# A change to a kernel

A Trainium2 kernel in raw Bass for eight cores. Each change is traced through the code before it is run; then its result is given, and at the end why.

## The inputs

From the reference program:

~~~python
D_MODEL = 1024
BATCH = 4
SEQ = 4096
DEPTH = 1
GRID_W = 64
HEAD_DIM = 64
D_ATTN = D_MODEL // 2
N_Q_HEADS = D_ATTN // HEAD_DIM
N_KV_HEADS = 2
Q_PER_KV = N_Q_HEADS // N_KV_HEADS
D_KV = N_KV_HEADS * HEAD_DIM
Q_BLOCK = 128
ROPE_THETA = 10000.0
AXIS_DIM = HEAD_DIM // 2
N_FREQ = AXIS_DIM // 2
D_LRU = D_MODEL // 2
LRU_BLOCKS = 8
LRU_BLOCK_W = D_LRU // LRU_BLOCKS
LRU_C = 8.0
CONV_W = 4
CONV_PAD = (2, 1)
N_DIR = 2
D_MIX = D_ATTN + D_LRU
D_IN = D_ATTN + 2 * D_KV + 2 * D_LRU
D_FF = 4 * D_MODEL
D_PLE = 256
NORM_EPS = 1e-6
def setup_inputs(seed: int = 0) -> dict:
    key = jax.random.key(seed)
    ks = jax.random.split(key, 24)
    f32 = jnp.float32
    nrm = lambda k, shape, s: jax.random.normal(k, shape, f32) * s
    gain = lambda k, shape: 1.0 + 0.02 * jax.random.normal(k, shape, f32)
    u = jax.random.uniform(ks[12], (DEPTH, N_DIR, D_LRU), f32, 0.9, 0.999)
    a0 = u ** (1.0 / LRU_C)
    lam = jnp.log(a0) - jnp.log1p(-a0)
    return {
        "x": nrm(ks[0], (BATCH, SEQ, D_MODEL), 1.0),
        "p": nrm(ks[1], (DEPTH, BATCH, SEQ, D_PLE), 1.0),
        "mix_norm": gain(ks[2], (DEPTH, D_MODEL)),
        "w_in": nrm(ks[3], (DEPTH, D_MODEL, D_IN), D_MODEL ** -0.5),
        "q_norm": gain(ks[4], (DEPTH, HEAD_DIM)),
        "k_norm": gain(ks[5], (DEPTH, HEAD_DIM)),
        "conv_w": nrm(ks[6], (DEPTH, CONV_W, D_LRU), CONV_W ** -0.5),
        "conv_b": nrm(ks[7], (DEPTH, D_LRU), 0.01),
        "lru_wa": nrm(ks[8], (DEPTH, N_DIR, LRU_BLOCKS, LRU_BLOCK_W, LRU_BLOCK_W), LRU_BLOCK_W ** -0.5),
        "lru_ba": nrm(ks[9], (DEPTH, N_DIR, D_LRU), 0.01),
        "lru_wx": nrm(ks[10], (DEPTH, N_DIR, LRU_BLOCKS, LRU_BLOCK_W, LRU_BLOCK_W), LRU_BLOCK_W ** -0.5),
        "lru_bx": nrm(ks[11], (DEPTH, N_DIR, D_LRU), 0.01),
        "lru_lambda": lam,
        "attn_out_norm": gain(ks[13], (DEPTH, D_ATTN)),
        "lru_out_norm": gain(ks[14], (DEPTH, D_LRU)),
        "w_out": nrm(ks[15], (DEPTH, D_MIX, D_MODEL), D_MIX ** -0.5),
        "mlp_norm": gain(ks[16], (DEPTH, D_MODEL)),
        "w_up": nrm(ks[17], (DEPTH, D_MODEL, D_FF), D_MODEL ** -0.5),
        "w_down": nrm(ks[18], (DEPTH, D_FF, D_MODEL), D_FF ** -0.5),
        "ple_norm": gain(ks[19], (DEPTH, D_MODEL)),
        "w_ple_gate": nrm(ks[20], (DEPTH, D_MODEL, D_MODEL), D_MODEL ** -0.5),
        "w_ple_proj": nrm(ks[21], (DEPTH, D_PLE, D_MODEL), D_PLE ** -0.5),
        "final_norm": gain(ks[22], (D_MODEL,)),
    }
~~~

## The kernel

This version passes the check below. Parts that the changes do not touch are left out, as marked.

~~~python
import numpy as np
import concourse.bass as bass
import concourse.mybir as mybir
from concourse.bass_utils import run_bass_kernel_spmd
F32 = mybir.dt.float32
BF16 = mybir.dt.bfloat16
ALU = mybir.AluOpType
AF = mybir.ActivationFunctionType
AX = mybir.AxisListType
D = 1024
S_FULL = 4096
TOK = 2048
D_IN = 1792
D_FF = 4096
EPS = 1e-6
N_CORES = 8
SCALE = 64 ** -0.5
TABLES = {"ln": "natural_log_exp_and_others", "tanh": "exp_and_others", "gelu": "gelu_and_others", "sqrt": "sqrt_and_others"}
P_MIX, P_MLP, P_PLE, P_CONV, P_CONVB, P_LBA, P_LBX, P_LAM, P_AG, P_LG, P_FG = 0, 8, 16, 24, 44, 48, 56, 64, 72, 76, 80
M_NB, M_TMP, M_THI, M_TLO, M_HBA, M_HBX, M_HCL = 16, 17, 24, 44, 64, 72, 80
class T:
    def __init__(self, nc, name, ncols, dt, at):
        self.ap = nc.alloc_sbuf_tensor_at(name, [128, ncols], dt, offset=at)[:, :]
        self.pstep = self.ap.ap[0][0]
        self.ncols = ncols
    def v(self, off, dims, p0=0, np_=128):
        return bass.AP(self.ap.tensor, self.ap.offset + p0 * self.pstep + off,
                       [[self.pstep, np_]] + [list(d) for d in dims])
    def c(self, lo, hi, p0=0, np_=128):
        return self.v(lo, [[1, hi - lo]], p0, np_)
    def full(self):
        return self.c(0, self.ncols)
    def rev(self, off, n):
        return self.v(off + n - 1, [[-1, n]])
class Place:
    def __init__(self, nc, at, end):
        self.nc, self.at, self.end = nc, at, end
    def take(self, name, ncols, dt):
        t = T(self.nc, name, ncols, dt, self.at)
        self.at += (ncols * (4 if dt == F32 else 2) + 63) // 64 * 64
        assert self.at <= self.end, (name, self.at, self.end)
        return t
class Count:
    def __init__(self, sem):
        self.sem, self.n = sem, 0
    def on(self, inst):
        inst.then_inc(self.sem, 1)
        self.n += 1
        return self.n
NIT = 512
GATES = [(cc_, 1, 3 - j_) if j_ < 4 else (cc_, 0, j_ - 4) for cc_ in range(4) for j_ in range(6)]
CONV_OF = [4 * cc_ + j_ if j_ < 4 else 4 * cc_ + 7 - j_ for cc_ in range(4) for j_ in range(6)]
N_SET = 6
ROOTS = 4
STEPS = [("conv", 0), ("conv", 1)]
for g_ in range(24):
    STEPS += [("gate", g_, 0), ("gate", g_, 1)]
    c_ = {0: 4 * (g_ // 6) + 3 if g_ >= 6 else 2, 1: 3 if g_ < 6 else None, 2: 4 * (g_ // 6) + 4, 3: 4 * (g_ // 6) + 5,
          5: 4 * (g_ // 6) + 6}.get(g_ % 6)
    if c_ is not None and c_ < 16:
        STEPS.append(("conv", c_))
STEP = {s_: k_ for k_, s_ in enumerate(STEPS)}
PAIR_OF = [(4, 0, 2, 6)[k_ % 4] for k_ in range(len(STEPS))]
def tail_units(tb):
    us = [("assq", tb), ("gap", 4.3)]
    us += [("out", tb, d) for d in range(8)]
    us += [("gap", 1.5)]
    us += [("up", tb, j) for j in range(4)] + [("hssq", tb, 0)] + [("up", tb, j) for j in range(4, 32)]
    us += [("down", tb, d, part) for d in range(8) for part in range(4)]
    us += [("gap", 3.0), ("hssq", tb, 1), ("pgate", tb, 0)]
    for d in range(1, 8):
        us += [("pgate", tb, d), ("proj", tb, d - 1)]
    us += [("proj", tb, 7), ("gap", 2.5), ("hssq", tb, 2)]
    return us
COST = {"lssq": 2.0, "assq": 0.86, "out": 1.72, "hssq": 1.72, "up": 1.72, "down": 1.72, "pgate": 1.72, "proj": 0.43}
def added(tb, k):
    return tb < 2 or (tb == 2 and k == 0)
def squares_until(tb, k):
    return sum(1 if added(t_, k) else 8 for t_ in range(tb + 1))
EMPTIES = {"lssq": "a", "assq": "a", "out": "d", "hssq": "a", "up": "a", "down": "d", "pgate": "d", "proj": "d", "qp": "d", "qt": "d"}
# ... lines 81 to 87 stand in the diff
    tot_, sum_ = sum(costs_), 0.0
    for u_, c_ in zip(us_, costs_):
# ... lines 90 to 98 stand in the diff
N_DOWN = sum(1 for u_ in REST if u_[0] == "down")
LAST = (REST[:4] + FOURTH[:1] + REST[4:N_DOWN] + FOURTH[1:5] + REST[N_DOWN:-1] + FOURTH[5:9] + REST[-1:] + FOURTH[9:])
BESIDE = {u_ for s_ in SLOTS for u_ in s_}
UNITS = [u_ for s_ in SLOTS for u_ in s_] + LAST
USE, EMPTIED, BANK, USE_BEFORE = {}, [], [], []
for i_, u_ in enumerate(UNITS):
    if u_[0] in EMPTIES:
        if u_[0] in ("down", "qp") and u_[-1]:
            USE[u_] = USE[u_[:-1] + (0,)]
            continue
        USE[u_] = k_ = len(EMPTIED)
        e_ = EMPTIES[u_[0]]
        EMPTIED.append((e_, 1 + sum(1 for x_, _ in EMPTIED if x_ == e_)))
        if i_ < len(UNITS) - len(LAST):
            BANK.append(6 + k_ % 2)
        else:
            BANK.append((6, 7, 0, 1, 2, 3)[k_ % 6])
        USE_BEFORE.append(max([j_ for j_ in range(k_) if BANK[j_] == BANK[k_]] + [-1]))
ROOT = {u_: i_ + 1 for i_, u_ in enumerate(u_ for u_ in UNITS if u_[0] in ("assq", "hssq"))}
def piece_of(u):
    at = {"out": 0, "up": 2, "down": 10, "pgate": 18}
    if u[0] not in at:
        return None
    return 20 * u[1] + at[u[0]] + (u[2] if u[0] == "down" else u[2] // 4)
PIECES = []
LAST_USE = {}
for u_ in UNITS:
    if piece_of(u_) is not None:
        if piece_of(u_) not in PIECES:
            PIECES.append(piece_of(u_))
        LAST_USE[piece_of(u_)] = USE[u_]
N_RING = 3
RING = {p_: (i_ % N_RING, i_ // N_RING + 1) for i_, p_ in enumerate(PIECES)}
def build_program():
    nc = bass.Bass("TRN2", target_bir_lowering=False)
    def din(name, shape):
        return nc.dram_tensor(name, list(shape), F32, kind="ExternalInput").ap()
    xT_d = din("xT", [D, S_FULL])
    pT_d = din("pT", [256, TOK])
    w_in = din("w_in", [D, D_IN])
    ropeC = din("ropeC", [S_FULL, 64])
    ropeS = din("ropeS", [S_FULL, 64])
    gqk = din("gqk", [1, 256])
    prm_d = din("prm", [128, 96])
    wbd_d = din("wbd", [16 * 128, 128])
    wst_d = din("wst", [20 * 128, 4096])
    w_proj = din("w_proj", [128, 2048])
    out_d = nc.dram_tensor("out", [D, TOK], F32, kind="ExternalOutput").ap()
    wqb_d = nc.dram_tensor("wqb", [128, 4096], BF16).ap()
    xb_d = nc.dram_tensor("xb", [3 * 128, 4096], BF16).ap()
    wbf_d = nc.dram_tensor("wbf", [20 * 128, 4096], BF16).ap()
    w_in_v = w_in.rearrange("(c p) n -> p c n", p=128)
    xT_v = xT_d.rearrange("(c p) n -> p c n", p=128)
    out_v = out_d.rearrange("(c p) n -> p c n", p=128)
    END = 229344
    K = Place(nc, 16512, END)
    identf = K.take("identf", 128, F32)
    identb = K.take("identb", 128, BF16)
    ones = K.take("ones", 128, BF16)
    onef = K.take("onef", 16, F32)
    prm = K.take("prm", 96, F32)
    gq = K.take("gq", 256, F32)
    misc = K.take("misc", 96, F32)
    thb = K.take("thb", 20, BF16)
    colQ = K.take("colQ", 16, F32)
    KT = [K.take(f"KT{i}", 512, BF16) for i in range(8)]
    VX = [K.take(f"VX{i}", 4 * 192, BF16) for i in range(8)]
    QT = [K.take(f"QT{i}", 4 * 512, BF16) for i in range(4)]
    WP = K.take("WP", 2048, BF16)
# ... lines 168 to 193 left out
    qnb = [A.take(f"qn{k}", 640, F32) for k in range(2)]
    t2b = [A.take(f"t2{k}", 640, F32) for k in range(2)]
    qrb = [A.take(f"qr{k}", 640, BF16) for k in range(2)] + [T(nc, "qr2", 640, BF16, dn_at)]
# ... lines 197 to 215 left out
    for i in range(N_SET):
# ... lines 217 to 219 left out
        LA.append(at_.take(f"la{i}", 1024, F32))
        LI.append(at_.take(f"li{i}", 1024, F32))
# ... lines 222 to 224 left out
    HB = C.take("HB", 2048, F32)
# ... lines 226 to 258 left out
    psf = nc.alloc_psum_tensor("ps", [128, 4096], F32)[:, :]
    psb = psf.bitcast(BF16)
    def PS(bank, off, dims, p0=0, np_=128):
        st = psf.ap[0][0]
        return bass.AP(psf.tensor, psf.offset + p0 * st + bank * 512 + off, [[st, np_]] + [list(d) for d in dims])
    def PSB(bank, off, dims, p0=0, np_=128):
# ... lines 265 to 285 left out
    s_fp, s_fa, s_fd = sem("s_fp"), sem("s_fa"), sem("s_fd")
# ... lines 287 to 308 left out
    with nc.Block() as block:
        @block.sync
        def _(e):
# ... lines 312 to 362 left out
            e.wait_ge(s_fp, USE["qt", 15] + 1)
            x_load(0)
            for n, w in enumerate(PIECES):
# ... lines 366 to 384 left out
        def _(e):
# ... lines 386 to 413 left out
            def rotate(t):
                blk, i, k = t // 4, t % 4, t % 2
                o, sl = with_q(blk), blk % 2
                sq_, qn, t2, qr = sqb[k], qnb[k], t2b[k], qrb[t % 3]
# ... lines 418 to 422 left out
                if o:
                    e.tensor_tensor(out=t2.v(0, [[256, 2], [32, 8], [1, 32]]), in0=qn.v(256, [[-256, 2], [32, 8], [1, 32]]),
                                    in1=GSq[sl].v(i * 64, [[32, 2], [0, 8], [1, 32]]), op=ALU.mult)
                q.on(e.tensor_tensor(out=t2.v(512, [[64, 2], [32, 2], [1, 32]]), in0=qn.v(576, [[-64, 2], [32, 2], [1, 32]]),
# ... lines 427 to 431 left out
                if o:
                    e.tensor_tensor(out=qr.v(0, [[32, 2], [64, 8], [1, 32]]), in0=sq_.v(0, [[256, 2], [32, 8], [1, 32]]),
                                    in1=t2.v(0, [[256, 2], [32, 8], [1, 32]]), op=ALU.add)
                e.tensor_tensor(out=qr.v(512, [[32, 2], [64, 2], [1, 32]]), in0=sq_.v(512, [[64, 2], [32, 2], [1, 32]]),
# ... lines 436 to 464 left out
            for k, s in enumerate(STEPS):
# ... lines 466 to 471 left out
            def lssq(tb):
                if tb == 0:
                    e.wait_ge(s_yg, 8)
                if tb >= 2:
                    e.wait_ge(s_fp, USE["lssq", tb - 2] + 1)
                for cc in range(4):
                    i_ = square(ylq[tb % 2].c(cc * 512, (cc + 1) * 512), YLF[cc].c(tb * 512, (tb + 1) * 512))
                i_.then_inc(s_ylq, 1)
            def qp(t, part):
                if part:
                    e.wait_ge(s_fd, EMPTIED[USE["qp", t, 0]][1])
                    square(sqf[t % 2].full(), qf[t % 2].full()).then_inc(s_sqq, 1)
            def qn(t):
                blk, i, k = t // 4, t % 4, t % 2
                e.wait_ge(s_tq, blk)
                e.wait_ge(s_qnq, t - 3)
                q.on(e.tensor_tensor(out=t2f[k].v(0, [[256, 2], [32, 8], [1, 32]]), in0=qnf[k].v(256, [[-256, 2], [32, 8], [1, 32]]),
                                     in1=tqS[blk - 1].v(i * 64, [[32, 2], [0, 8], [1, 32]]), op=ALU.mult))
                if t >= 7:
                    e.wait_ge(s_fp, USE["qt", t - 3] + 1)
                e.wait_ge(s_cpq, t - 3)
                e.wait_ge(q.sem, q.n)
                e.tensor_tensor(out=qrf[t % 3].v(0, [[32, 2], [64, 8], [1, 32]]), in0=sqf[k].v(0, [[256, 2], [32, 8], [1, 32]]),
                                in1=t2f[k].v(0, [[256, 2], [32, 8], [1, 32]]), op=ALU.add).then_inc(s_qrq, 1)
            def y_sq(u):
                if u >= 4:
                    e.wait_ge(s_fp, USE["assq", u // 4 - 1] + 1)
                e.wait_ge(s_y0, u + 1)
                square(ysq[u % 4].full(), y0[u % 4].full()).then_inc(s_ysq, 1)
            def h_sq(tb, d, k):
                if added(tb, k):
                    h_ = H[tb % 2].c(d * 512, (d + 1) * 512)
                    if d == 0:
                        q.on(square(sum_h.full(), h_))
                        return
                    q.on(square(sq_n[d % 2].full(), h_))
                    e.wait_ge(q.sem, q.n)
                    if d < 7:
                        q.on(e.tensor_tensor(out=sum_h.full(), in0=sum_h.full(), in1=sq_n[d % 2].full(), op=ALU.add))
                    else:
                        e.tensor_tensor(out=sum_b.full(), in0=sum_h.full(), in1=sq_n[d % 2].full(), op=ALU.add).then_inc(s_hs[k], 1)
                    return
                square(SQ_[tb].c(d * 512, (d + 1) * 512), H[tb % 2].c(d * 512, (d + 1) * 512)).then_inc(s_hs[k], 1)
            def out(tb, d):
                if d == 0:
                    if tb == 0:
                        e.wait_ge(s_yln, 16)
                    elif tb < 3:
                        e.wait_ge(s_fp, USE["hssq", tb - 1, 2] + 1)
                e.wait_ge(s_fd, EMPTIED[USE["out", tb, d]][1])
                h_sq(tb, d, 0)
            def up(tb, j):
                if j == 0:
                    if tb:
                        e.wait_ge(s_fp, USE["proj", tb - 1, 7] + 1)
                    e.dma_start(out=pb.v(0, [[512, 2], [1, 512]]),
                                in_=pT_d.rearrange("(c p) n -> p c n", p=128)[:, :, tb * 512:(tb + 1) * 512]).then_inc(d_pb, 16)
            def down(tb, d, part):
                if part == 3:
                    if d == 0:
                        e.wait_ge(s_fp, USE["hssq", tb, 0] + 1)
                    e.wait_ge(s_h2, 8 * tb + d + 1)
                    h_sq(tb, d, 1)
            def proj(tb, d):
                if d == 0:
                    e.wait_ge(s_fp, USE["hssq", tb, 1] + 1)
                e.wait_ge(s_h3, 8 * tb + d + 1)
                h_sq(tb, d, 2)
            def hssq(tb, k):
                if tb == 3 and k == 2:
                    e.wait_ge(s_r, ROOT["hssq", tb, 2])
# ... lines 543 to 549 stand in the diff
                for u in SLOTS[m] if m < PAIRS else []:
                    if u[0] in todo:
                        todo[u[0]](*u[1:])
            for u in LAST:
                if u[0] in todo:
                    todo[u[0]](*u[1:])
        @block.tensor
        def _(e):
            def mm(out, lhsT, rhs, start, stop):
                return e.matmul(out, lhsT=lhsT, rhs=rhs, start=start, stop=stop)
            def ssq(blk):
                e.wait_ge(s_sqx, blk + 1)
                if blk >= 5:
                    e.wait_ge(s_sqp, blk - 4)
                if blk:
                    e.wait_ge(s_col, blk)
                for c in range(8):
                    i_ = mm(PS(6, 0, [[1, 512]]), ones.full(), sqx.c(c * 512, (c + 1) * 512), c == 0, c == 7)
                i_.then_inc(s_ssq, 1)
            def cols(blk):
                e.wait_ge(s_l, blk + 1)
                for i in range(4):
                    i_ = mm(PS(6, i, [[1, 1]]), lb[blk % 2].c(i * 128, (i + 1) * 128, np_=1), onef.c(0, 1, np_=1), True, True)
                i_.then_inc(s_cpe, 1)
            def qk_transpose(t):
                e.wait_ge(s_qr, t + 1)
                if t >= 1:
                    e.wait_ge(s_qke, t)
                qr = qrb[t % 3]
                if with_q(t // 4):
                    for g in range(4):
                        e.transpose(out=PSB(7, g * 128, [[1, 128]]), in_=qr.c(g * 128, (g + 1) * 128), identity=identb.full())
                e.transpose(out=PSB(7, 512, [[1, 128]]), in_=qr.c(512, 640), identity=identb.full()).then_inc(s_qt, 1)
            def fm_group(blk, j, n):
                if n == 0:
                    e.wait_ge(s_winf, 8)
                if n == 4:
                    e.wait_ge(s_wing, 8)
                if n >= 2:
                    e.wait_ge(s_fme, n - 1)
                for c in range(8):
                    i_ = mm(PS(4 + n % 2, 0, [[1, 512]]), winf.c(c * 1024 + j * 128, c * 1024 + (j + 1) * 128),
                            xT[blk % 3].c(c * 512, (c + 1) * 512), c == 0, c == 7)
                i_.then_inc(s_fm, 1)
            def qkv(t):
                blk, i = t // 4, t % 4
                x_, b0 = xT[blk % 3], (t % 2) * 2
                if t == 0:
                    e.wait_ge(d_x0[0], 16)
                    e.wait_ge(d_x0[1], 16)
                elif i == 0:
                    e.wait_ge(d_xT[blk % 3], 16 * ((blk - 1) // 3 + 1))
                if t >= 2:
                    e.wait_ge(s_vx, t - 1)
                    e.wait_ge(s_qn, t - 1)
                for c in range(8):
                    if t == 0:
                        e.wait_ge(s_winq, c + 1)
                    if with_q(blk):
                        mm(PS(b0, 0, [[1, 512]]), x_.c(c * 512 + i * 128, c * 512 + (i + 1) * 128),
                           winq.c(c * 768, c * 768 + 512), c == 0, c == 7)
                    i_ = mm(PS(b0 + with_q(blk), 0, [[1, 256]]), x_.c(c * 512 + i * 128, c * 512 + (i + 1) * 128),
                            winq.c(c * 768 + 512, c * 768 + 768), c == 0, c == 7)
                i_.then_inc(s_qkv, 1)
            e.wait_ge(s_const, 1)
            ssq(0)
            qkv(0)
            cols(0)
            qkv(1)
            for n in range(4):
# ... lines 620 to 644 left out
            def qk(n):
# ... lines 646 to 648 left out
                if n == 128:
                    e.wait_ge(s_fd, EMPTIED[USE["qt", 15]][1])
# ... lines 651 to 682 left out
            def qp(t, part):
                u, blk, i = ("qp", t, part), t // 4, t % 4
# ... lines 685 to 692 left out
            def qt(t):
                u = ("qt", t)
# ... lines 695 to 700 left out
            def lssq(tb):
                u = ("lssq", tb)
# ... lines 703 to 707 left out
            def assq(tb):
                u = ("assq", tb)
# ... lines 710 to 731 left out
            def hssq(tb, k):
                u = ("hssq", tb, k)
# ... lines 734 to 742 left out
            def up(tb, j):
                u = ("up", tb, j)
# ... lines 745 to 752 left out
            def down(tb, d, part):
                u = ("down", tb, d, part)
# ... lines 755 to 775 left out
            def proj(tb, d):
                u = ("proj", tb, d)
# ... lines 778 to 784 left out
            todo = {"lssq": lssq, "assq": assq, "out": out, "hssq": hssq, "up": up,
                    "down": down, "pgate": pgate, "proj": proj, "qp": qp, "qt": qt}
# ... lines 787 to 804 left out
            for k, s in enumerate(STEPS):
# ... lines 806 to 835 left out
            for m in range(PAIRS):
# ... lines 837 to 841 left out
                for u in SLOTS[m]:
                    if u[0] in todo:
                        todo[u[0]](*u[1:])
                if m % 16 == 0:
                    pv(2 * m)
            for u in LAST:
                todo[u[0]](*u[1:])
        @block.scalar
        def _(e):
# ... lines 851 to 854 left out
            def table(*names):
                if not loaded or loaded[-1] not in names:
                    e.preload_act_table_set(TABLES[names[0]])
                    loaded.append(names[0])
            tmp = misc.c(M_TMP, M_TMP + 8)
            table("ln")
# ... lines 861 to 949 left out
                    logs(blk + 1)
                if t >= 4:
                    part2(t - 2)
                if t >= 24 and t % 2 == 0:
                    diagonals((t - 24) // 2)
            part2(30)
            part2(31)
            def gate(g, ty):
                cc, d, p = GATES[g]
                k, col = g % N_SET, d * 4 + cc
                if g >= N_SET:
                    e.wait_ge(s_scan, g - N_SET + 1)
                e.wait_ge(s_rp, STEP["gate", g, ty] + 1)
                table("tanh")
                act((LA, LI)[ty][k].full(), PB(("gate", g, ty)), AF.Tanh, scale=0.5,
                    bias=misc.c((M_HBA, M_HBX)[ty] + col, (M_HBA, M_HBX)[ty] + col + 1)).then_inc(s_ra, 1)
            def decay(g):
                cc, d, p = GATES[g]
                k, col = g % N_SET, d * 4 + cc
                table("tanh")
                e.wait_ge(s_ra, 2 * g + 1)
                act(LA[k].full(), LA[k].full(), AF.Exp, scale=misc.c(M_HCL + col, M_HCL + col + 1),
                    bias=misc.c(M_HCL + col, M_HCL + col + 1)).then_inc(s_aa, 1)
            def square(g):
                e.wait_ge(s_aa, g + 1)
                if g >= 3:
                    e.wait_ge(s_mul, g - 2)
                q.on(act(LR[g % 3].full(), LA[g % N_SET].full(), AF.Square))
                return q.n
            def root_of(g, n):
                e.wait_ge(q.sem, n)
                act(LR[g % 3].full(), LR[g % 3].full(), AF.Sqrt, scale=-0.25, bias=0.25).then_inc(s_sqt, 1)
            def roots(b):
                table("sqrt")
                g = ROOTS * b
                n = [square(g), square(g + 1)]
                for k in range(ROOTS):
                    root_of(g + k, n[k])
                    if k + 2 < ROOTS:
                        n.append(square(g + k + 2))
            gelu()
            e.wait_ge(s_msc, 1)
            for g in range(24):
                gate(g, 0)
                gate(g, 1)
                if g and g % ROOTS == 0:
                    roots(g // ROOTS - 1)
                decay(g)
            roots(24 // ROOTS - 1)
            def exp(n):
                e.wait_ge(s_qk, n + 1)
                if n == 0:
                    e.wait_ge(s_scan, 20)
                if n >= 4:
                    e.wait_ge(s_pv, n // 2 - 1)
                table("tanh", "ln")
                act(PT[n % 4].full(), PS(2 * (n % 2), 0, [[1, 1024]]), AF.Exp, scale=SCALE,
                    bias=misc.c(M_NB, M_NB + 1)).then_inc(s_exp, 1)
            def sums_out(u):
                e.wait_ge(s_pv, 16 * u + 16)
                if u >= 4:
                    e.wait_ge(s_yan, 4 * (u // 4))
                act(y0[u % 4].full(), PS(4, 0, [[1, 512]]), AF.Copy).then_inc(s_ua, 1)
            def lssq(tb):
                u = ("lssq", tb)
                table("ln")
                e.wait_ge(s_fp, USE[u] + 1)
                if tb >= 2:
                    e.wait_ge(s_yln, 4 * (tb - 1))
# ... lines 1019 to 1025 stand in the diff
                if t >= 6:
                    e.wait_ge(s_qnq, t - 5)
                q.on(act(ssf[k].c(8, 16), ssf[k].c(0, 8), AF.Ln, scale=1.0 / 64, bias=colQ.c(t, t + 1)))
                e.wait_ge(q.sem, q.n)
                act(ssf[k].c(16, 24), ssf[k].c(8, 16), AF.Exp, scale=-0.5).then_inc(s_srq, 1)
            def root(u, ri, scale, power):
                e.wait_ge(s_fp, USE[u] + 1)
                act(rr[ri % 2].full(), FB(u), AF.Ln, scale=scale, bias=EPS).then_inc(s_fa, 1)
                e.wait_ge(s_fa, EMPTIED[USE[u]][1])
                act(rr[ri % 2].full(), rr[ri % 2].full(), AF.Exp, scale=power).then_inc(s_r, 1)
            def assq(tb):
                table("ln")
                if tb == 0:
                    e.wait_ge(s_yln, 16)
                else:
                    e.wait_ge(s_fd, EMPTIED[USE["pgate", min(tb - 1, 1), 7]][1])
                root(("assq", tb), 0, 1.0 / 512, -0.5)
            def hssq(tb, k):
                table("ln")
                if k == 0 and tb:
                    e.wait_ge(s_o, 8 * tb)
                elif k == 1:
                    e.wait_ge(s_yan, 4 * tb + 4 if tb < 2 else 16)
                    if tb == 3:
                        e.wait_ge(s_fd, EMPTIED[USE["pgate", 2, 7]][1])
                elif k == 2:
                    e.wait_ge(s_fd, EMPTIED[USE["down", tb, 7, 3]][1])
                root(("hssq", tb, k), 1 + k, 1.0 / D, (-1.0, -0.5, -0.5)[k])
            def up(tb, j):
                m = 32 * tb + j
                e.wait_ge(s_fp, USE["up", tb, j] + 1)
                if m >= 2:
                    e.wait_ge(s_at, m - 1)
                act(rl[j % 2].full(), FB(("up", tb, j)), AF.Relu).then_inc(s_fa, 1)
            def h_bf(tb, gcol, d):
                act(HB_[tb].c(d * 512, (d + 1) * 512), H[tb % 2].c(d * 512, (d + 1) * 512), AF.Copy,
                    scale=prm.c(gcol + d, gcol + d + 1)).then_inc(s_hb, 1)
            def out_after(tb, d):
                if d == 0 and 0 < tb < 3:
                    e.wait_ge(s_fp, USE["pgate", tb - 1, 7] + 1)
                e.wait_ge(s_fd, EMPTIED[USE["out", tb, d]][1])
                h_bf(tb, P_MLP, d)
            def down_after(tb, d, part):
                if part == 3:
                    e.wait_ge(s_h2, 8 * tb + d + 1)
                    h_bf(tb, P_PLE, d)
            def pgate_after(tb, d):
                e.wait_ge(s_fd, EMPTIED[USE["pgate", tb, d]][1])
                table("tanh")
                act(gz[d % 2].full(), gz[d % 2].full(), AF.Tanh, scale=0.5).then_inc(s_gz, 1)
            def proj_after(tb, d):
# ... lines 1077 to 1083 stand in the diff
                if m < PAIRS:
                    exp(2 * m)
                if m and m % 16 == 0:
                    sums_out(m // 16 - 1)
                if m < PAIRS:
                    exp(2 * m + 1)
                for u in (SLOTS[m - 1] if m else []) + (LAST if m == PAIRS else []):
                    if before and before[0] in after:
                        after[before[0]](*before[1:])
                    if u[0] in todo:
                        todo[u[0]](*u[1:])
                    before = u
        @block.vector
        def _(e):
            q = Count(q_dve)
            def tt(out, in0, in1, op):
                return e.tensor_tensor(out=out, in0=in0, in1=in1, op=op)
            def ts(out, in0, s1, op0):
                return e.tensor_scalar(out=out, in0=in0, scalar1=s1, scalar2=None, op0=op0)
            def stt(out, in0, scalar, in1, op0, op1):
                return e.scalar_tensor_tensor(out=out, in0=in0, scalar=scalar, in1=in1, op0=op0, op1=op1)
            def sync(inst):
                e.wait_ge(q.sem, q.on(inst))
            e.wait_ge(d_prm, 32)
            ts(misc.c(M_HBA, M_HBA + 8), prm.c(P_LBA, P_LBA + 8), 0.5, ALU.mult)
            ts(misc.c(M_HBX, M_HBX + 8), prm.c(P_LBX, P_LBX + 8), 0.5, ALU.mult)
            q.on(e.tensor_copy(out=thb.full(), in_=prm.c(P_CONV, P_CONV + 20)))
            e.wait_ge(s_lam, 1)
            sync(ts(misc.c(M_HCL, M_HCL + 8), misc.c(M_TMP, M_TMP + 8), -4.0, ALU.mult))
            q.on(e.tensor_copy(out=misc.c(M_THI, M_THI + 20), in_=thb.full()))
            e.tensor_reduce(out=misc.c(M_TMP, M_TMP + 1), in_=gq.c(0, 64), axis=AX.X, op=ALU.max, apply_absolute_value=True)
            sync(e.tensor_reduce(out=misc.c(M_TMP + 1, M_TMP + 2), in_=gq.c(128, 192), axis=AX.X, op=ALU.max,
                                 apply_absolute_value=True))
            q.on(tt(misc.c(M_TLO, M_TLO + 20), prm.c(P_CONV, P_CONV + 20), misc.c(M_THI, M_THI + 20), ALU.subtract))
            sync(tt(misc.c(M_NB, M_NB + 1), misc.c(M_TMP, M_TMP + 1), misc.c(M_TMP + 1, M_TMP + 2), ALU.mult))
            ts(misc.c(M_NB, M_NB + 1), misc.c(M_NB, M_NB + 1), -8.0, ALU.mult).then_inc(s_msc, 1)
            def tabs(blk):
                sl = blk % 2
                e.wait_ge(d_tab[sl], 32 * (blk // 2 + 1))
                if blk >= 2:
                    e.wait_ge(s_qr, 4 * (blk - 1))
                tC, tS = tabC[sl].v(0, [[64, 4], [1, 64]]), tabS[sl].v(0, [[64, 4], [1, 64]])
                if with_q(blk):
                    tt(GCq[sl].v(0, [[64, 4], [1, 64]]), tC, gq.v(0, [[0, 4], [1, 64]]), ALU.mult)
                    tt(GSq[sl].v(0, [[64, 4], [1, 64]]), tS, gq.v(64, [[0, 4], [1, 64]]), ALU.mult)
                tt(GCk[sl].v(0, [[64, 4], [1, 64]]), tC, gq.v(128, [[0, 4], [1, 64]]), ALU.mult)
                tt(GSk[sl].v(0, [[64, 4], [1, 64]]), tS, gq.v(192, [[0, 4], [1, 64]]), ALU.mult).then_inc(s_tab, 1)
            def part1(t):
                o, k = with_q(t // 4), t % 2
                sq_, sst = sqb[k], sstb[k]
                e.wait_ge(s_sq, t + 1)
                if o:
                    e.tensor_reduce(out=sst.c(0, 8), in_=sq_.v(0, [[32, 8], [256, 2], [1, 32]]), axis=AX.XY, op=ALU.add)
                e.tensor_reduce(out=sst.c(8, 10), in_=sq_.v(512, [[32, 2], [64, 2], [1, 32]]), axis=AX.XY,
                                op=ALU.add).then_inc(s_ss, 1)
            def part2(t):
                blk, i, k = t // 4, t % 4, t % 2
                o, sl = with_q(blk), blk % 2
                b0 = (t % 2) * 2
                ko = 512 if o else 0
                sq_, qn, sst = sqb[k], qnb[k], sstb[k]
                e.wait_ge(s_srt, t + 1)
                if o:
                    tt(qn.v(0, [[256, 2], [32, 8], [1, 32]]), PS(b0, 0, [[256, 2], [32, 8], [1, 32]]),
                       sst.v(20, [[0, 2], [1, 8], [0, 32]]), ALU.mult)
                tt(qn.v(512, [[64, 2], [32, 2], [1, 32]]), PS(b0, ko, [[64, 2], [32, 2], [1, 32]]),
                   sst.v(28, [[0, 2], [1, 2], [0, 32]]), ALU.mult).then_inc(s_qn, 1)
                e.wait_ge(s_qn, t + 1)
                e.wait_ge(s_tab, blk + 1)
                if o:
                    tt(sq_.v(0, [[256, 2], [32, 8], [1, 32]]), qn.v(0, [[256, 2], [32, 8], [1, 32]]),
                       GCq[sl].v(i * 64, [[32, 2], [0, 8], [1, 32]]), ALU.mult)
                i_ = tt(sq_.v(512, [[64, 2], [32, 2], [1, 32]]), qn.v(512, [[64, 2], [32, 2], [1, 32]]),
# ... lines 1157 to 1160 left out
                t2, qr = t2b[k], qrb[t % 3]
                e.wait_ge(s_qr, max(t - 1, 4))
                n_ = q.on(tt(t2.v(512, [[64, 2], [32, 2], [1, 32]]), qn.v(576, [[-64, 2], [32, 2], [1, 32]]),
# ... lines 1164 to 1166 left out
                tt(qr.v(512, [[32, 2], [64, 2], [1, 32]]), sq_.v(512, [[64, 2], [32, 2], [1, 32]]),
# ... lines 1168 to 1236 left out
            def scan(g):
# ... lines 1238 to 1245 left out
                if d == 0:
                    init = HF[0].c(1023, 1024) if p else 0.0
                    o_, a_, u_ = hf.full(), la.full(), li.full()
                else:
                    init = 0.0 if p == 3 else HB.c(1024, 1025) if p == 0 else HF[(j - 1) % 2].c(0, 1)
                    o_ = hf.rev(0, 1024) if p >= 2 else HB.rev(p * 1024, 1024)
                    a_, u_ = la.rev(0, 1024), li.rev(0, 1024)
                e.tensor_tensor_scan(out=o_, data0=a_, data1=u_, initial=init, op0=ALU.mult,
# ... lines 1254 to 1298 left out
            def qp(t, part):
                if part:
                    if t >= 6:
                        e.wait_ge(s_sqq, t - 5)
                    e.wait_ge(s_fp, USE["qp", t, 0] + 1)
                    e.tensor_copy(out=qf[t % 2].full(), in_=FB(("qp", t, 0))).then_inc(s_fd, 1)
            def qs(t):
                k = t % 2
                if t % 4 == 0:
                    b = t // 4 - 1
                    e.wait_ge(d_tq[b], 32)
                    for t_, o in ((tqC[b], 0), (tqS[b], 64)):
                        i_ = tt(t_.v(0, [[64, 4], [1, 64]]), t_.v(0, [[64, 4], [1, 64]]), gq.v(o, [[0, 4], [1, 64]]), ALU.mult)
                    i_.then_inc(s_tq, 1)
                if t >= 6:
                    e.wait_ge(s_srq, t - 5)
                e.wait_ge(s_sqq, t - 3)
                e.tensor_reduce(out=ssf[k].c(0, 8), in_=sqf[k].v(0, [[32, 8], [256, 2], [1, 32]]), axis=AX.XY,
                                op=ALU.add).then_inc(s_ssf, 1)
            def qn(t):
# ... lines 1319 to 1324 left out
                   ssf[k].v(16, [[0, 2], [1, 8], [0, 32]]), ALU.mult).then_inc(s_qnq, 1)
                e.wait_ge(s_qnq, t - 3)
                tt(sqf[k].v(0, [[256, 2], [32, 8], [1, 32]]), qnf[k].v(0, [[256, 2], [32, 8], [1, 32]]),
                   tqC[blk - 1].v(i * 64, [[32, 2], [0, 8], [1, 32]]), ALU.mult).then_inc(s_cpq, 1)
            def qt(t):
                u, blk, i = ("qt", t), t // 4, t % 4
                e.wait_ge(s_fp, USE[u] + 1)
                e.tensor_copy(out=QT[blk].v(i * 128, [[512, 4], [1, 128]]),
                              in_=PSB(BANK[USE[u]], 0, [[128, 4], [1, 128]])).then_inc(s_fd, 1)
            def lssq(tb):
                e.wait_ge(s_rl, tb + 1)
                e.wait_ge(s_yg, 8)
                for cc in range(4):
                    stt(GX[cc].c(tb * 512, (tb + 1) * 512), YLF[cc].c(tb * 512, (tb + 1) * 512),
                        prm.c(P_LG + cc, P_LG + cc + 1), rlt[tb % 2].full(), ALU.mult, ALU.mult).then_inc(s_yln, 1)
            def assq(tb):
                if tb == 0:
                    e.wait_ge(s_yln, 16)
                e.wait_ge(s_r, ROOT["assq", tb])
                for g in range(4):
                    stt(yan[g].full(), y0[g].full(), prm.c(P_AG + g, P_AG + g + 1), rr[0].full(), ALU.mult,
                        ALU.mult).then_inc(s_yan, 1)
            def h(tb, d):
                return H[tb % 2].c(d * 512, (d + 1) * 512)
            def out(tb, d):
                u = ("out", tb, d)
                e.wait_ge(s_fp, USE[u] + 1)
                e.wait_ge(d_hx[tb % 2], 16 * (tb // 2 + 1))
                tt(h(tb, d), FB(u), h(tb, d), ALU.add).then_inc(s_fd, 1)
            def up_after(tb, j):
                e.wait_ge(s_fa, EMPTIED[USE["up", tb, j]][1])
                tt(AT.c(j * 512, (j + 1) * 512), rl[j % 2].full(), rl[j % 2].full(), ALU.mult).then_inc(s_at, 1)
            def down(tb, d, part):
                if part < 3:
                    return
                u = ("down", tb, d, 3)
                e.wait_ge(s_r, ROOT["hssq", tb, 0])
                if d >= 2:
                    e.wait_ge(s_h2, 8 * tb + d - 1)
                elif tb:
                    e.wait_ge(s_h3, 8 * tb)
                e.wait_ge(s_fp, USE[u] + 1)
                tt(gz[d % 2].full(), FB(u), rr[1].full(), ALU.mult).then_inc(s_fd, 1)
                e.wait_ge(s_fd, EMPTIED[USE[u]][1])
                tt(h(tb, d), h(tb, d), gz[d % 2].full(), ALU.add).then_inc(s_h2, 1)
            def pgate(tb, d):
                u = ("pgate", tb, d)
                e.wait_ge(s_r, ROOT["hssq", tb, 1])
                if d < 2:
                    e.wait_ge(s_h2, 8 * tb + 8)
                else:
                    e.wait_ge(s_h3, 8 * tb + d - 1)
                e.wait_ge(s_fp, USE[u] + 1)
                tt(gz[d % 2].full(), FB(u), rr[0].full(), ALU.mult).then_inc(s_fd, 1)
            def proj(tb, d):
                u = ("proj", tb, d)
                e.wait_ge(s_gz, 8 * tb + d + 1)
                e.wait_ge(s_fp, USE[u] + 1)
                stt(gz[d % 2].full(), gz[d % 2].full(), 1.0, FB(u), ALU.add, ALU.mult).then_inc(s_fd, 1)
                e.wait_ge(s_fd, EMPTIED[USE[u]][1])
                stt(h(tb, d), gz[d % 2].full(), 0.5, h(tb, d), ALU.mult, ALU.add).then_inc(s_h3, 1)
            def hssq(tb, k):
                if k == 2:
                    e.wait_ge(s_r, ROOT["hssq", tb, 2])
                    e.wait_ge(s_h3, 8 * tb + 8)
                    if tb == 3:
                        e.wait_ge(s_fg, 8)
                        for d in range(0, 8, 2):
                            tt(fgh[d].full(), fgh[d].full(), rr[1].full(), ALU.mult).then_inc(s_o, 1)
# ... lines 1394 to 1400 stand in the diff
            for m in range(PAIRS + 2):
                if m and m % 16 == 0:
                    sums_out(m // 16 - 1)
                for u in SLOTS[m] if m < PAIRS else []:
                    if u[0] in todo:
                        todo[u[0]](*u[1:])
                    if before and before[0] in after:
                        after[before[0]](*before[1:])
                    before = u
                if m >= 16 and m % 16 < 2:
                    recip(m // 16 - 1, 2 * (m % 16))
                    recip(m // 16 - 1, 2 * (m % 16) + 1)
            for u in LAST:
                if u[0] in todo:
                    todo[u[0]](*u[1:])
                if before and before[0] in after:
                    after[before[0]](*before[1:])
                before = u
    return nc
def _rope_tables_local(t):
    rows = S_FULL // 64
    pos = np.arange(S_FULL)
    row = (pos // 64).astype(np.float32)
    col = (pos % 64).astype(np.float32)
    inv = (np.float32(10000.0) ** (-np.arange(16, dtype=np.float32) / np.float32(16))).astype(np.float32)
    ang_r = row[:, None] * inv[None, :]
    ang_c = col[:, None] * inv[None, :]
    cs = np.stack([np.cos(ang_r), np.cos(ang_c)], axis=1).astype(np.float32)
    sn = np.stack([np.sin(ang_r), np.sin(ang_c)], axis=1).astype(np.float32)
    C = np.concatenate([cs.reshape(S_FULL, 32), cs.reshape(S_FULL, 32)], axis=1)
    Sg = np.concatenate([-sn.reshape(S_FULL, 32), sn.reshape(S_FULL, 32)], axis=1)
    if t == 0:
        order = np.arange(S_FULL)
    else:
        order = np.concatenate([np.arange(4095, 2047, -1), np.arange(2047, -1, -1)])
    return np.ascontiguousarray(C[order]), np.ascontiguousarray(Sg[order])
def _perm_sai(v64):
    v = np.asarray(v64).reshape(2, 2, 16)
    perm = v.transpose(1, 0, 2).reshape(64)
    swap = v[:, ::-1, :].transpose(1, 0, 2).reshape(64)
    return perm, swap
def prep_inputs(inp):
    f = lambda a: np.ascontiguousarray(np.asarray(a, dtype=np.float32))
    x = f(inp["x"])
    p = f(inp["p"])[0]
    w_in = f(inp["w_in"])[0]
    qcols = np.zeros(512, np.int64)
    for s in range(2):
        for hp in range(8):
            head = (hp % 2) * 4 + hp // 2
            for a in range(2):
                for i in range(16):
                    qcols[s * 256 + hp * 32 + a * 16 + i] = head * 64 + a * 32 + s * 16 + i
    kcols = np.zeros(128, np.int64)
    for s in range(2):
        for h in range(2):
            for a in range(2):
                for i in range(16):
                    kcols[s * 64 + h * 32 + a * 16 + i] = 512 + h * 64 + a * 32 + s * 16 + i
    cols = np.concatenate([qcols, kcols, np.arange(640, D_IN)])
    w_in_p = np.ascontiguousarray(w_in[:, cols])
    gqp, gqs = _perm_sai(f(inp["q_norm"])[0])
    gkp, gks = _perm_sai(f(inp["k_norm"])[0])
    gqk = np.concatenate([gqp, gqs, gkp, gks])[None, :].astype(np.float32)
    def pc(v, n):
        return np.asarray(v, np.float32).reshape(n, 128).T
    conv_w = f(inp["conv_w"])[0]
    attn_g = f(inp["attn_out_norm"])[0].reshape(8, 64)
    ag = np.zeros((128, 4), np.float32)
# ... lines 1470 to 1488 left out
    for t in range(2):
# ... lines 1490 to 1513 left out
        for e in range(2):
            for ty, wsrc in enumerate((wa, wx)):
# ... lines 1516 to 1521 left out
    for c in range(N_CORES):
# ... lines 1523 to 1531 left out
        in_maps.append(m)
# ... lines 1533 to 1549 left out
~~~

## The check

Each version is built for the chip and then run in the instruction-level simulator with its race detector on. The run must end, and the outputs must be finite and agree with the reference within bounds. A version can fail by a data race, a semaphore race, a deadlock, NaN or inf, wrong values, a read of memory that it has not written, or a refusal by the build. The simulator fills memory that was never written with NaN and refuses most reads of bytes that still belong to an earlier tile. The race detector takes semaphore waits and drains, with what follows from them, as order. Queue order serves between TensorE's matmuls and transposes, except in the row-tile case below; on another engine it does not order a compute instruction's write after an earlier compute instruction's read, whatever the distance. It also counts as data races, when nothing orders them, two engines on one PSUM bank and 32-partition quadrant, reads included; two matmuls from different row tiles of one tiling mode into one bank and quadrant; and two Pool instructions in which different Q7 cores both read or both write the same 16 partitions, the cores being counted from each operand's start partition. A wait on an engine's compute instruction covers its earlier compute instructions. Most reads of SBUF or PSUM bytes last written under another tensor's name are refused, padding included.

## Change 1, to the kernel above

~~~diff
--- before.py
+++ after.py
@@ -81,7 +81,7 @@
 PAIRS = NIT // 2
 THIRD = tail_units(2)
 CUT = THIRD.index(("down", 2, 6, 0))
-WINDOWS = [([("lssq", tb_) for tb_ in range(4)], 20, 52), (tail_units(0), 67, 131), (tail_units(1), 131, 195), (THIRD[:CUT], 195, 256)]
+WINDOWS = [(tail_units(0), 67, 131), (tail_units(1), 131, 195), (THIRD[:CUT], 195, 256)]
 SLOTS = [[] for _ in range(PAIRS)]
 for us_, lo_, hi_ in WINDOWS:
     costs_ = [u_[1] if u_[0] == "gap" else 0.22 if u_[0] == "hssq" and added(*u_[1:]) else COST[u_[0]] for u_ in us_]
@@ -90,9 +90,13 @@
         if u_[0] != "gap":
             SLOTS[min(hi_ - 1, lo_ + int((hi_ - lo_) * sum_ / tot_))].append(u_)
         sum_ += c_
+for tb_, p_ in enumerate((9, 11, 16, 18)):
+    SLOTS[(0, 0, 10, 12)[tb_]].append(("lsq", tb_))
+    SLOTS[p_].append(("lssq", tb_))
+    SLOTS[p_ + 3].append(("ln", tb_))
 for t_ in range(4, 16):
-    p_ = 9 + round(3.6 * (t_ - 4))
-    for u_, o_ in ((("qp", t_, 0), 0), (("qp", t_, 1), 1), (("qs", t_), 2), (("qn", t_), 4), (("qt", t_), 7)):
+    p_ = 11 + round(3.6 * (t_ - 4))
+    for u_, o_ in ((("qp", t_, 0), 0), (("qp", t_, 1), 1), (("qs", t_), 2), (("qr", t_), 3), (("qn", t_), 5), (("qt", t_), 10)):
         SLOTS[p_ + o_].append(u_)
 REST = [u_ for u_ in THIRD[CUT:] if u_[0] != "gap"]
 FOURTH = [u_ for u_ in tail_units(3) if u_[0] != "gap"]
@@ -543,7 +547,7 @@
                     e.wait_ge(s_fg, 8)
                     for d in range(1, 8, 2):
                         e.tensor_tensor(out=fgh[d].full(), in0=fgh[d].full(), in1=rr[1].full(), op=ALU.mult).then_inc(s_op, 1)
-            todo = {"lssq": lssq, "out": out, "up": up, "down": down, "proj": proj, "hssq": hssq, "qp": qp, "qn": qn}
+            todo = {"lsq": lssq, "out": out, "up": up, "down": down, "proj": proj, "hssq": hssq, "qp": qp, "qn": qn}
             for m in range(PAIRS + 3):
                 if m >= 18 and (m - 18) % 16 == 0:
                     y_sq((m - 18) // 16)
@@ -1019,7 +1023,7 @@
                 act(rlt[tb % 2].full(), FB(u), AF.Ln, scale=1.0 / 512, bias=EPS).then_inc(s_fa, 1)
                 e.wait_ge(s_fa, EMPTIED[USE[u]][1])
                 act(rlt[tb % 2].full(), rlt[tb % 2].full(), AF.Exp, scale=-0.5).then_inc(s_rl, 1)
-            def qs(t):
+            def qr(t):
                 k = t % 2
                 table("ln")
                 e.wait_ge(s_ssf, t - 3)
@@ -1077,7 +1081,7 @@
                 if tb == 3:
                     e.wait_ge(s_h3, 8 * tb + d + 1)
                     act(fgh[d].full(), H[1].c(d * 512, (d + 1) * 512), AF.Copy, scale=prm.c(P_FG + d, P_FG + d + 1)).then_inc(s_fg, 1)
-            todo = {"lssq": lssq, "assq": assq, "hssq": hssq, "up": up, "qs": qs}
+            todo = {"lssq": lssq, "assq": assq, "hssq": hssq, "up": up, "qr": qr}
             after = {"out": out_after, "down": down_after, "pgate": pgate_after, "proj": proj_after}
             before = None
             for m in range(PAIRS + 1):
@@ -1394,7 +1398,7 @@
                         return
                     for d in range(8):
                         stt(h(tb, d), h(tb, d), prm.c(P_FG + d, P_FG + d + 1), rr[1].full(), ALU.mult, ALU.mult).then_inc(s_o, 1)
-            todo = {"lssq": lssq, "assq": assq, "out": out,
+            todo = {"ln": lssq, "assq": assq, "out": out,
                     "down": down, "pgate": pgate, "proj": proj, "hssq": hssq, "qp": qp, "qs": qs, "qn": qn, "qt": qt}
             after = {"up": up_after}
             before = None
~~~

### Trace

**Step 1. The hunks in order.**
- Hunk 1 drops the `lssq` window over slots 20 to 52 from `WINDOWS`.
- Hunk 2 places `lsq` at slots 0, 0, 10, 12; `lssq` at 9, 11, 16, 18; `ln` at 12, 14, 19, 21. It moves the base of `p_` from 9 to 11, adds `qr` at offset 3, and moves `qn` from 4 to 5 and `qt` from 7 to 10. This touches `USE`, `EMPTIED`, banks 6 and 7, `s_fp`, `s_fa`, `s_fd`.
- Hunk 3: Pool runs its `lssq` body under `lsq` (`ylq`, `s_ylq`).
- Hunks 4 and 5: ScalarE's `qs` becomes `qr` (`ssf`, `s_srq`).
- Hunk 6: VectorE's `lssq` body runs under `ln` (`rlt`, `GX`, `s_yln`).

**Step 2. The new slots.**
With `p_ = 11 + round(3.6 * (t_ - 4))`, `p_` for t = 4..15 is 11, 15, 18, 22, 25, 29, 33, 36, 40, 43, 47, 51. `qp` part 0 sits there and part 1 one slot later. `qt` sits at 21, 25, 28, 32, 35, 39, 43, 46, 50, 53, 57, 61. The `lssq` units are appended before the t loop, so they come first in their slots.
`lsq`, `ln`, `qs`, `qr` and `qn` are not in `EMPTIES`, so they take no use.
The uses are: 0 lssq0, 1 lssq1, 2 qp4, 3 qp5 (slot 15), 4 lssq2 (slot 16), 5 lssq3, 6 qp6, 7 qt4, and so on. Bank is `6 + k_ % 2`, so qp5 has bank 7 and lssq2 bank 6.

**Step 3. Are the `lsq` and `ln` chains free of cycles?**
Pool squares tb 0 and 1 at slot 0 after `e.wait_ge(s_yg, 8)`. tb 2 at slot 10 waits for lssq0 (slot 9), and tb 3 at slot 12 for lssq1 (slot 11).
ScalarE's lssq2 waits `s_yln` 4, from ln0 at slot 12; lssq3 waits 8, from ln1 at slot 14. Both are earlier than 16 and 18, so `rlt` reuse is covered. The places that increment `s_yg` are left out. No cycle is seen here.

**Step 4. Does the later `qt` break the reuse of `sqf`?**
Pool's `square(sqf[t % 2].full(), ...)` for t overwrites what Pool's add read in qn(t-2). Pool queue order does not order a write after an earlier read. With offset 7, qt(t-2) on VectorE came before the copy of qp(t,1); with offset 10 it comes after.
Other orders remain. For t = 6, qn(4) and qp(5,1) are both in slot 16, with qn(4) first. VectorE's qs(5) at slot 17 waits `s_sqq` 2, and the wait on square 5 covers the earlier add. VectorE's copy for t = 6 at slot 19 follows, and Pool waits for its `s_fd`.
Where consecutive bases differ by 4, as for t = 7, Pool's qn(t-1) precedes qp(t,1) in one slot, and its `e.wait_ge(q.sem, q.n)` covers the add of qn(t-2). Every difference of 3 (t = 6, 8, 11, 13) follows a 4. Closed by those waits.

**Step 5. `ssf`, `qrf`, `t2f`.**
ScalarE's `qr` waits `s_qnq, t - 5` before rewriting columns 16 to 24, and VectorE's qs waits `s_srq, t - 5`. Both are produced in earlier slots.
`qrf[t % 3]` waits for `USE["qt", t - 3] + 1`; qt(t-3) is at slot `p_t - 1` or `p_t`, before qn(t) at `p_t + 5`. `t2f` is covered by square t through `s_qnq`. No fault there.

**Step 6. Do the `s_fd` counts match the order of emptying?**
qp's count is given at part 0, but the copy runs at part 1. No `qt` falls between the two parts for any t: slots 25 and 43 hold a `qt` and a `qp` part 0, and the `qt` of lower t is appended first. The counts hold.

**Step 7. Does `s_fp` still mean what its waits assume?**
All waits use `USE[u] + 1`. Both parts of qp share one use: `USE[u_] = USE[u_[:-1] + (0,)]`. VectorE reads only at part 1. PE's qp body is left out; one use shared over two parts points to one increment, after part 1, as with `down`.
The PE order around qp5 is qp(5,0) in slot 15, then lssq2, then qp(5,1) in slot 16. Six slot entries earlier, lssq0, lssq1 and qp4 have brought `s_fp` to 3. lssq2 then raises it to 4 and qp(5,1) to 5, although qp5 has use 3 and lssq2 use 4.
ScalarE's lssq2 waits for 5, which is late but safe. VectorE's qp(5,1) does `e.wait_ge(s_fp, USE["qp", t, 0] + 1)`, which is `s_fp >= 4`. The increment of lssq2 meets it.

**Step 8. Why did the earlier placement survive the same crossing?**
Formerly lssq1 was at slot 28, between qp(9,0) at 27 and qp(9,1) at 28. VectorE then ran its own `lssq` first in slot 28: it waited `s_rl`, which ScalarE raises only after `s_fp >= USE[lssq1] + 1`. That number was reached only after qp(9,1) as well. So VectorE's copy was ordered by that detour.
Now VectorE's half is `ln`, and ln2 is at slot 19. In slot 16 VectorE runs qn(4) and then qp(5,1). qn(4) depends on t = 4's chain, which does not include qp(5,1). `t >= 6` is false, so no other wait stands in the copy.

**Step 9. The consequence.**
`e.tensor_copy(out=qf[1].full(), in_=FB(("qp", 5, 0)))` reads bank 7, all quadrants, while PE's qp(5,1) matmuls into bank 7 follow lssq2 with nothing ordering them before the read. The Trainium skill's page on PSUM says that a TensorE write and a VectorE read in one bank and quadrant must be kept apart by a semaphore.
Values could go wrong too, but the unordered pair is there whatever the timing.

**Step 10. Other places.**
lssq1 and qp4 in slot 11 do not cross, nor do lssq3 and qp6 in slot 18, since lssq comes before part 0. qt15 at slot 61 precedes both pair 64, where qk(128) waits for it, and the tail at slot 67. No deadlock appears.

**Step 11. Weighing.**
The forecast is a data race on PSUM bank 7 between PE's qp(5,1) and VectorE's copy of qp5, because moving `ln` away removed the wait that repaired the crossed `s_fp` count. It rests on PE's unseen increment being at part 1, which the shared use supports. A semaphore complaint or wrong values are less likely first reports.

Verdict before the run: it fails with a data race (chance of passing: 10 in 100).

### Result

The version failed with a data race.

~~~text
PsumBankConflict: PSUM bank conflict (core 0): DVE READ(ps) and the earlier PE WRITE(ps) both use PSUM bank 7, partitions 0-31, and nothing orders them: the earlier instruction is PE instruction #1605 and engine DVE is only synchronized with PE instructions through #1592.
Prior Instruction I-3277 :  PE Matmult out=[dt.float32@ps_set+3584:[[4096, 32], [1, 512]]] in=[dt.bfloat16@wq_192_set+3584:[[4096, 128], [1, 512]], dt.bfloat16@xq0_193_set+3712:[[4096, 128], [1, 32]]] start_tensor_calc=False stop_tensor_calc=True tile_size=(128, 32) tile_position=(0, 0) 
Current Instruction I-21656 : DVE TensorCopy out=[dt.float32@qf1_203_set:[[512, 128], [1, 512]]] in=[dt.float32@ps_set+3584:[[4096, 128], [1, 512]]]  update:S[s_fd]++1
~~~

## Trying a fix

Step 7 found it, with steps 8 and 9: DVE's TensorCopy into qf1 waits `s_fp >= 4`, which lssq2 meets before the PE Matmult writing bank 7 in qp(5,1). A repair must keep lssq2 outside the pair; slot 15 places it before qp(5,0).

~~~diff
--- before.py
+++ after.py
@@ -91,5 +91,5 @@
             SLOTS[min(hi_ - 1, lo_ + int((hi_ - lo_) * sum_ / tot_))].append(u_)
         sum_ += c_
-for tb_, p_ in enumerate((9, 11, 16, 18)):
+for tb_, p_ in enumerate((9, 11, 15, 18)):
     SLOTS[(0, 0, 10, 12)[tb_]].append(("lsq", tb_))
     SLOTS[p_].append(("lssq", tb_))
~~~

In slot 15 lssq2 is appended before qp(5,0), so lssq2 takes use 3 in bank 7 and qp5 use 4 in bank 6. The copy then waits for 5, reached likely only by qp(5,1). No other use falls between two parts. ln2 moves to slot 18, still after lssq2 and before ln3; lssq2 needs ln0 from slot 12 and squares from slot 10. The remaining risk is a hidden second race in left-out lines. Chance of passing: 77 in 100.

The patched version passed the check.

The run confirms that this one placement clears the reported race and that no other fault hid behind it in the check; the patched version was not run on a chip. The patch cures the fault: it reorders the units and adds no wait. The try's "A repair must keep lssq2 outside the pair" is too strict: with `lssq2` left in slot 16, a copy that waited for `s_fp` 5 would be ordered after `qp(5,1)` too. It gives up no part of the change, only one slot of distance from `lsq2` to `lssq2`. That `qp(5,1)` alone completes the count rests on PE lines left out, as the forecast's "likely" admits.

## Why change 1 failed

The rule that decides the case is that of a shared count: a number taken at part 0 of `qp` orders the copy by itself only if no other use completes between the two parts. The copy needs that order because it reads the sums that the matmuls of `qp(5,1)` write. The check's bank rule and the Trainium skill's PSUM page ask for it as well: two engines on one bank and quadrant at the same time raise an error and spoil reads. A chip is open to the same harm (not run).

Before the change, VectorE's own `lssq` body in slot 28, with its wait on `s_rl`, protected the copy of `qp(9,1)`, the one place where the counts then crossed; the copy of `qp(5,1)` had no crossing to be protected from.

The trace in hindsight. The forecast was right. Step 7 decided it, with step 8 naming the lost wait. One loose count in step 7 is false: "Six slot entries earlier, lssq0, lssq1 and qp4 have brought `s_fp` to 3". `qp(4,1)`, the last of them, stands five entries before `lssq2`, and `lssq0` and `lssq1` stand further back; the value 3 is right and nothing rests on the six. Step 7's single PE increment at part 1 rested on left-out lines; both results agree with it. Steps 5 and 8 also lean on VectorE's `qn`, whose waits are partly left out; for step 8 the message confirms that no order reaches the copy.

To carry over. When units on a shared counting semaphore are moved, list the producer's completion order against the assigned use numbers, above all where a two-part unit takes its number at its first part. Where they cross, find the wait that hides it and check that the same change does not move it.
